# Two-layer transformer trunk with sparse-attention mixers and gated feed-forward blocks

A Trainium2 kernel in Tile, and a series of changes to it. Each change is traced through the code, then its result is given.

The kernel runs 256 tokens of width 1024 through an even mixer, a gated feed-forward block, an odd mixer and a second feed-forward block, then a final norm. `Weights` streams float32 weight tiles over the sync queue and splits each into an F32R `hi` and `lo` half on the scalar and vector engines. `project` and `residual` accumulate three matmuls per weight slice in PSUM banks. The eight banks are shared by the tags `mm` (4), `s` (2) and `tp` (2). Tile derives the semaphores and slot waits from the reads and writes, and `pin` (`tc.keep_in_program_order`) fixes the issue order of chosen instructions.

## The inputs

The reference program's inputs, by name, type and shape:

~~~text
x: float32 [1, 256, 1024]
norm_mix: float32 [2, 1024]
norm_ffn: float32 [2, 1024]
norm_final: float32 [1024]
ev_w_in: float32 [1, 1024, 3048]
ev_kv_gain: float32 [1, 128]
ev_w_uk: float32 [1, 8, 64, 128]
ev_w_uv: float32 [1, 8, 128, 64]
ev_lambda: float32 [1, 4, 64]
ev_subln: float32 [1, 128]
ev_w_out: float32 [1, 1024, 1024]
od_w_in: float32 [1, 1024, 2608]
od_cmp_pe: float32 [1, 2, 32, 64]
od_cmp_w1: float32 [1, 2, 2048, 128]
od_cmp_w2: float32 [1, 2, 128, 64]
od_w_out: float32 [1, 1024, 1024]
ffn_w_gate: float32 [2, 1024, 2816]
ffn_w_up: float32 [2, 1024, 2816]
ffn_w_down: float32 [2, 2816, 1024]
~~~

## The kernel

This version passes the check below. Parts that the changes do not touch are left out, as marked.

~~~python
import math
import numpy as np
import concourse.bass as bass
from concourse import mybir
F32 = mybir.dt.float32
F32R = mybir.dt.float32r
BF16 = mybir.dt.bfloat16
AF = mybir.ActivationFunctionType
ALU = mybir.AluOpType
AX = mybir.AxisListType
PSUM = bass.MemoryType.PSUM
D = 1024
T = 256
P = 128
NT = T // P
KD = D // P
DFF = 2816
KF = DFF // P
EPS = 1e-6
NEG = -1e30
TAKEN = -3e38
TOPK = 64
WARM = 9
EV_CHUNKS = [328, 416, 384, 384, 512, 512, 512]
OD_CHUNKS = [304, 256, 512, 512, 512, 512]
FF_CHUNKS = [256] * 11
WCOLS = 1024
def in_tiles(chunks):
    return [(2, w) for w in chunks for _ in range(KD // 2)]
def ff_kk(w):
    return WCOLS // w
def layer_tiles(chunks):
    tiles = in_tiles(chunks) + [(1, D)] * KD
    for w in FF_CHUNKS:
        tiles += [(ff_kk(w), w)] * (2 * KD // ff_kk(w))
    return tiles + [(1, D)] * KF
C_ID = 0
C_MASK = C_ID + P
C_ROPE = C_MASK + T
ROPE_W = 64 + 64 + 32 + 32
C_CMP = C_ROPE + NT * ROPE_W
C_BM = C_CMP + NT * 16
C_END = C_BM + 8
LEAD_W = EV_CHUNKS[0]
LEAD = [(0,), (1,), (2, 3), (4, 5), (6, 7)]
def lead_cols(ks):
    return (KD if ks[0] == 0 else 0) + len(ks) * (T + LEAD_W)
V_MIX0, V_FFN0, V_MIX1, V_FFN1, V_FIN = (i * D for i in range(5))
V_KV = 5 * D
V_SUB = V_KV + P
V_LAM = V_SUB + P
V_END = V_LAM + 256
W1_N = 2 * 16 * P
W2_O = W1_N
PE_O = W2_O + 3 * 64
CW_N = PE_O + 32
class Weights:
    def __init__(self, tc, pool, rpool, lead, flats, specs, ahead, bufs, spare):
        self.tc, self.pool, self.rpool, self.ahead, self.bufs, self.spare = tc, pool, rpool, ahead, bufs, spare
        self.queue = [(None, 2, LEAD_W) for _ in lead]
        self.raw = list(lead)
        for flat, tiles in zip(flats, specs):
            off = 0
            for kk, w in tiles:
                n = kk * w
                self.queue.append((flat[off : off + P * n].rearrange("(p c) -> p c", p=P), kk, w))
                off += P * n
        self.ready = []
        self.used = 0
    def load(self, upto):
        while len(self.raw) < min(upto, len(self.queue)):
            src, kk, w = self.queue[len(self.raw)]
            raw = self.spare(len(self.raw)) or self.rpool.tile([P, WCOLS], F32, tag="raw", bufs=self.bufs[0], name="w_raw")
            self.tc.keep_in_program_order(self.tc.nc.sync.dma_start(raw[:, : kk * w], src))
            self.raw.append([raw[:, : kk * w]])
    def prepare(self, upto, behind=False):
        nc = self.tc.nc
        while len(self.ready) < min(upto, len(self.queue)):
            i = len(self.ready)
            self.load(i + 1)
            raw = self.raw[i]
            self.raw[i] = None
            _, kk, w = self.queue[i]
            n = kk * w
            hi = self.pool.tile([P, WCOLS], F32R, tag="hi", bufs=self.bufs[1], name="w_hi")
            lo = self.pool.tile([P, WCOLS], F32R, tag="lo", bufs=self.bufs[1], name="w_lo")
            o = 0
            for part in raw:
                c = slice(o, o + part.shape[-1])
                act = nc.scalar.activation(hi[:, c], part, AF.Copy)
                if behind:
                    self.tc.keep_in_program_order(act)
                nc.vector.tensor_sub(lo[:, c], part, hi[:, c])
                o = c.stop
            self.ready.append((hi[:, :n].rearrange("p (k c) -> p k c", k=kk), lo[:, :n].rearrange("p (k c) -> p k c", k=kk)))
    def next(self, hold=1):
        i = self.used
        self.used += 1
        self.prepare(i + 1 + max(0, self.ahead - (hold - 1)))
        got = self.ready[i]
        self.ready[i] = None
        return got
def trunk(tc, x, lead, w0, w1, sm0, cw, vec, cst, out, dbg=None):
    nc = tc.nc
    V, A, G, TE = nc.vector, nc.scalar, nc.gpsimd, nc.tensor
    from contextlib import ExitStack
    ctx = ExitStack()
    base = ctx.enter_context(tc.tile_pool(name="base", bufs=1, side="right"))
    rpool = ctx.enter_context(tc.tile_pool(name="rpool", bufs=1, side="right"))
    ap = ctx.enter_context(tc.tile_pool(name="acts", bufs=1, side="right"))
    wpool = ctx.enter_context(tc.tile_pool(name="wpool", bufs=1, side="left"))
    wide_pool = ctx.enter_context(tc.tile_pool(name="widep", bufs=1, side="left"))
    psum = ctx.enter_context(tc.tile_pool(name="psum", bufs=1, space=PSUM))
    def mm_bank(name):
        return psum.tile([P, 512], F32, tag="mm", bufs=4, name=name)
    def s_bank(name):
        return psum.tile([P, 512], F32, tag="s", bufs=2, name=name)
    def t_bank(name):
        return psum.tile([P, 512], F32, tag="tp", bufs=2, name=name)
    def nat(name):
        return ap.tile([P, 512], F32, tag="nat", bufs=4, name=name)
    tiles = [layer_tiles(EV_CHUNKS), layer_tiles(OD_CHUNKS)]
    def spare(i):
        lead = 0 if i < len(tiles[0]) else 5
        i -= len(tiles[0]) if lead else 0
        n = sum(KD // 2 for _ in (EV_CHUNKS, OD_CHUNKS)[bool(lead)])
        if i % 5 == 4 and lead <= i < n - 2:
            return ap.tile([P, D], F32, tag="gain", bufs=1, name="w_raw")
        return None
    lead_pool = tc.tile_pool(name="leadp", bufs=1, side="left", reuse_waits="tile")
    lp_ = lead_pool.__enter__()
    pieces = []
    off = 0
    for i, ks in enumerate(LEAD):
        n = lead_cols(ks)
        pieces.append((ks, lp_.tile([P, n], F32, tag=f"lead{i}", name="lead"), lead[off : off + P * n].rearrange("(p c) -> p c", p=P)))
        off += P * n
    lead_x, lead_w = [None] * KD, [[] for _ in range(KD // 2)]
    gcol = pieces[0][1][:, :KD]
    lead_pairs = [None] + [tile[:, : 2 * T] for _, tile, _ in pieces[2:]]
    for ks, tile, _ in pieces:
        o = KD if ks[0] == 0 else 0
        for j, k in enumerate(ks):
            lead_x[k] = tile[:, o + j * T : o + (j + 1) * T]
        o += len(ks) * T
        lead_w[ks[0] // 2].append(tile[:, o : o + len(ks) * LEAD_W])
    W = Weights(tc, wpool, rpool, lead_w, [w0, w1], [tiles[0][KD // 2 :], tiles[1]], ahead=4, bufs=(4, 7), spare=spare)
    xs = [base.tile([P, D], F32, tag=f"x{t}", name=f"x{t}") for t in range(NT)]
    con = base.tile([P, C_END], F32, tag="con", name="con")
    small = base.tile([P, V_END - V_KV], F32, tag="small", name="small")
    gains = {}
    def new_gain(off):
        gains[off] = ap.tile([P, D], F32, tag="gain", bufs=1, name="gain")
    def load_gain(off, q, c=slice(0, D)):
        return q.dma_start(gains[off][:, c], vec[off + c.start : off + c.stop].partition_broadcast(P))
    def gain(off):
        new_gain(off)
        tc.keep_in_program_order(load_gain(off, nc.sync))
    half_pow = base.tile([P, 8], F32, tag="half", name="half")
    V.memset(half_pow, -0.5)
    A.activation(half_pow[:, 7:8], half_pow[:, 6:7], AF.Copy)
    pin = tc.keep_in_program_order
    one = base.tile([P, 1], F32, tag="one", name="one")
    V.memset(one, 1.0)
    warm = ap.tile([P, 512], BF16, tag="sq", bufs=2, name="warm")
    V.memset(warm, 0.0)
    wb = s_bank("warm_ps")
    for i in range(WARM):
        TE.matmul(wb, warm[:, :P], warm, start=i == 0, stop=i == WARM - 1)
    def load_x(t, h):
        c = slice(512 * h, 512 * h + 512)
        pin(nc.sync.dma_start(xs[t][:, c], x[t * P : (t + 1) * P, c]))
    for _, tile, src in pieces:
        pin(nc.sync.dma_start(tile, src))
    W.load(KD // 2 + 1)
    pin(nc.sync.dma_start(con, cst))
    W.load(KD // 2 + 3)
    pin(nc.sync.dma_start(small, vec[V_KV:V_END].partition_broadcast(P)))
    W.load(KD // 2 + 6)
    ident = con[:, C_ID : C_ID + P]
    def mask(t):
        return con[:, C_MASK + (1 - t) * P : C_MASK + T]
    def tab(t, d):
        o = C_ROPE + t * ROPE_W + (0 if d == 64 else 128)
        return con[:, o : o + d], con[:, o + d : o + 2 * d]
    def evac(dst, src):
        A.activation(dst, src, AF.Copy)
    def rsqrt_eps(dst, ms):
        n = dst.shape[-1]
        V.tensor_scalar(dst, ms, EPS, None, op0=ALU.add)
        G.tensor_tensor(dst, dst, half_pow[:, :n], op=ALU.pow)
    def rsqrt_sum(dst, ms):
        V.tensor_scalar(dst, ms[:, 0:1], ms[:, 1:2], EPS, op0=ALU.add, op1=ALU.add)
        G.tensor_tensor(dst, dst, half_pow[:, :1], op=ALU.pow)
    def small_tile(n, tag, bufs=4):
        return ap.tile([P, n], F32, tag=tag, bufs=bufs, name=tag)
    def new_aT(pool):
        return [[pool.tile([P, KD, P], F32R, tag="aT", bufs=2 * NT, name="aT") for _ in range(2)] for _ in range(NT)]
    def new_wide():
        w = wide_pool.tile([P, KD, 2, T], F32R, tag="aW", name="aW")
        return w, [[w[:, :, z, t * P : (t + 1) * P] for z in range(2)] for t in range(NT)]
    def split(hi, lo, src):
        A.activation(hi, src, AF.Copy)
        V.tensor_sub(lo, src, hi)
    def split_T(dst, k0, src, n, behind=False):
        pt = t_bank("pt_a").rearrange("p (k c) -> p k c", k=4)
        for i in range(n):
            mmi = TE.transpose(pt[:, i], src[:, i * P : (i + 1) * P], ident)
            if behind:
                pin(mmi)
        split(dst[0][:, k0 : k0 + n], dst[1][:, k0 : k0 + n], pt[:, :n])
    class Norm:
        def __init__(self, goff):
            self.goff = goff
            self.wide, self.aT = new_wide()
            self.rs = [small_tile(1, "rs") for _ in range(NT)]
            self.last = None
            self.ms = [None] * NT
        def finish(self):
            if self.last is not None:
                split_T(self.aT[NT - 1], 4, self.last, 4, behind=True)
                self.last = None
        def half(self, t, h):
            c = slice(512 * h, 512 * h + 512)
            xg = nat("xg")
            V.tensor_mul(xg, xs[t][:, c], gains[self.goff][:, c])
            if (t, h) == (NT - 1, 1):
                self.last = xg
            else:
                split_T(self.aT[t], 4 * h, xg, 4)
            self.square(t, h)
        def square(self, t, h):
            c = slice(512 * h, 512 * h + 512)
            if h == 0:
                self.ms[t] = small_tile(2, "ms2")
            ms = self.ms[t]
            sq = ap.tile([P, 512], BF16, tag="sq", bufs=2, name="sq")
            pin(A.activation(sq, xs[t][:, c], AF.Square, scale=1.0 / math.sqrt(D), accum_out=ms[:, h : h + 1]))
            if h == 1:
                rsqrt_sum(self.rs[t], ms)
    class First:
        def __init__(self):
            self.wide, self.aT = new_wide()
            self.rs = [small_tile(1, "rs") for _ in range(NT)]
        def part(self, k):
            g = gcol[:, k : k + 1]
            pin(A.activation(self.wide[:, k, 0], lead_x[k], AF.Copy, scale=g))
            V.scalar_tensor_tensor(self.wide[:, k, 1], lead_x[k], g, self.wide[:, k, 0], op0=ALU.mult, op1=ALU.subtract)
        def squares(self, t):
            for i in range(2):
                k = 4 * t + 2 * i
                sq = xs[t][:, 512 * i : 512 * i + 512]
                if k >= 2:
                    pin(A.activation(sq, lead_pairs[k // 2], AF.Square, scale=1.0 / math.sqrt(D)))
                else:
                    for j in range(2):
                        pin(A.activation(sq[:, j * T : (j + 1) * T], lead_x[k + j], AF.Square, scale=1.0 / math.sqrt(D)))
            s = xs[t][:, :512]
            V.tensor_add(s, s, xs[t][:, 512:])
            if t:
                V.tensor_add(s, s, xs[0][:, :512])
                V.tensor_add(s[:, :T], s[:, :T], s[:, T:])
        def finish(self):
            pm = t_bank("ps_ms")
            for t in range(NT):
                pin(TE.matmul(pm[:, t : t + 1], xs[1][:, t * P : (t + 1) * P], one, start=True, stop=True))
            for t in range(NT):
                rsqrt_eps(self.rs[t], pm[:, t : t + 1])
    class Final:
        def __init__(self):
            self.ms = [small_tile(2, "ms2") for _ in range(NT)]
            self.y = [[nat("y") for _ in range(2)] for _ in range(NT)]
        def half(self, t, h):
            ms = self.ms[t]
            c = slice(512 * h, 512 * h + 512)
            sq = ap.tile([P, 512], BF16, tag="sq", bufs=2, name="sq")
            A.activation(sq, xs[t][:, c], AF.Square, scale=1.0 / math.sqrt(D), accum_out=ms[:, h : h + 1])
            V.tensor_mul(self.y[t][h], xs[t][:, c], gains[V_FIN][:, c])
            if h == 1:
                rf = small_tile(1, "ms")
                rsqrt_sum(rf, ms)
                for h in range(2):
                    c = slice(512 * h, 512 * h + 512)
                    y = self.y[t][h]
                    if h == 0:
                        A.activation(y, y, AF.Copy, scale=rf)
                    else:
                        V.tensor_scalar(y, y, rf, None, op0=ALU.mult)
                    (A, nc.sync)[h].dma_start(out[t * P : (t + 1) * P, c], y)
    def mm3(ps, act, k, wh, wl, start, stop):
        TE.matmul(ps, act[0][:, k], wh, start=start, stop=False)
        TE.matmul(ps, act[0][:, k], wl, start=False, stop=False)
        TE.matmul(ps, act[1][:, k], wh, start=False, stop=stop)
    def project(aT, w, amid=None, bank=mm_bank):
        kk = 2
        n = KD // kk
        ps = [bank("ps_in") for _ in range(NT)]
        for g in range(n):
            wh, wl = W.next()
            for i in range(kk):
                for t in range(NT):
                    mm3(ps[t][:, :w], aT[t], g * kk + i, wh[:, i], wl[:, i], g == 0 and i == 0, g == n - 1 and i == kk - 1)
            if amid and g == n // 2 - 1:
                amid()
        return ps
    def residual(act, nk, tail, nxt, rs=None, amid=None):
        ps = [[mm_bank("ps_out") for _ in range(2)] for _ in range(NT)]
        def one(t, h, k, wt):
            c = slice(512 * h, 512 * h + 512)
            mm3(ps[t][h], act[t], k, wt[0][:, 0, c], wt[1][:, 0, c], k == 0, k == nk - 1)
        for k in range(nk - tail):
            wt = W.next()
# ... lines 313 to 315 left out
        last = [W.next(hold=tail) for _ in range(tail)]
        if amid:
            order = [(0, 0, 0, tail), (0, 1, 0, tail // 2), (1, 0, 0, tail), (0, 1, tail // 2, tail), (1, 1, 0, tail)]
        elif isinstance(nxt, Final):
            order = [(t, h, 0, tail) for t, h in ((0, 0), (0, 1), (1, 0), (1, 1))]
        else:
            order = [(t, h, 0, tail) for t, h in ((0, 0), (1, 0), (0, 1), (1, 1))]
        for t, h, k0, k1 in order:
            c = slice(512 * h, 512 * h + 512)
            for k in range(k0, k1):
                one(t, h, nk - tail + k, last[k])
            if amid:
                amid()
                amid = lambda: None
            if k1 < tail:
                continue
            if t == NT - 1 and h == 1:
                W.prepare(W.used + 2)
            if rs is None:
                V.tensor_add(xs[t][:, c], ps[t][h], xs[t][:, c])
            else:
                V.scalar_tensor_tensor(xs[t][:, c], ps[t][h], rs[t], xs[t][:, c], op0=ALU.mult, op1=ALU.add)
            nxt.half(t, h)
    def rope(pool, dst, src, rs, t, nb, d):
        cos, sin = tab(t, d)
        h = d // 2
        b = pool.tile([P, 512], F32, tag="rope_b", bufs=2, name="rope_b")[:, : nb * d].rearrange("p (b d) -> p b d", b=nb)
        V.scalar_tensor_tensor(dst, src, rs, cos.unsqueeze(1).broadcast_to([P, nb, d]), op0=ALU.mult, op1=ALU.mult)
        for o, s in ((0, h), (h, 0)):
            V.scalar_tensor_tensor(
                b[:, :, o : o + h], src[:, :, s : s + h], rs, sin[:, o : o + h].unsqueeze(1).broadcast_to([P, nb, h]), op0=ALU.mult, op1=ALU.mult
            )
        V.tensor_add(dst, dst, b)
    def softmax_terms(pool, s, m, scale, bias, e, den, n):
        V.tensor_tensor_reduce(e, s, m, -scale, 3e38, ALU.add, ALU.min, bias)
        A.activation(e, e, AF.Exp, scale=-1.0, bias=bias, accum_out=den)
    def ffn(nm, goff):
        wide, rs = nm.wide, nm.rs
        gain(goff)
        nxt = Final() if goff == V_FIN else Norm(goff)
        with tc.tile_pool(name="ffn", bufs=1, side="left", reuse_waits="tile") as fp:
            hh = fp.tile([P, KF, T], F32R, tag="hh", name="hT_hi")
            hl = fp.tile([P, KF, T], F32R, tag="hl", name="hT_lo")
            ones = fp.tile([P, P], F32, tag="ones", name="ones")
            G.memset(ones, 1.0)
            rB = fp.tile([P, T], F32, tag="rB", name="rB")
            def spread():
                dg = nat("dg")
                pb = t_bank("ps_r")
                for t in range(NT):
                    c = slice(t * P, (t + 1) * P)
                    V.tensor_scalar(dg[:, c], ident, rs[t], None, op0=ALU.mult)
                    TE.matmul(pb[:, c], ones, dg[:, c], start=True, stop=True)
                evac(rB, pb[:, :T])
            f0 = 0
            for w in FF_CHUNKS:
                kk = ff_kk(w)
                nf = w // P
                gp = [mm_bank("ps_g") for _ in range(nf)]
                up = [s_bank("ps_u") for _ in range(nf)]
                for dst in (gp, up):
                    for g in range(KD // kk):
                        wh, wl = W.next()
                        for i in range(kk):
                            k = g * kk + i
                            for f in range(nf):
                                c = slice(f * P, (f + 1) * P)
                                TE.matmul(dst[f], wh[:, i, c], wide[:, k].rearrange("p z q -> p (z q)"), start=k == 0, stop=False)
                                TE.matmul(dst[f][:, :T], wl[:, i, c], wide[:, k, 0], start=False, stop=k == KD - 1)
                        nm.finish()
                    if dst is gp and f0 == 0:
                        spread()
                for f in range(nf):
                    sg = fp.tile([P, T], F32, tag="sg", bufs=3, name="sg")
                    hn = fp.tile([P, T], F32, tag="hn", bufs=3, name="hn")
                    evac(sg, gp[f][:, T:])
                    V.tensor_add(sg, gp[f][:, :T], sg)
                    V.tensor_mul(sg, sg, rB)
                    A.activation(sg, sg, AF.Silu)
                    evac(hn, up[f][:, T:])
                    V.tensor_add(hn, up[f][:, :T], hn)
                    V.tensor_mul(hn, hn, sg)
                    split(hh[:, f0 + f], hl[:, f0 + f], hn)
                f0 += nf
            hT = [[z[:, :, t * P : (t + 1) * P] for z in (hh, hl)] for t in range(NT)]
            residual(hT, KF, 3, nxt, rs)
        return nxt
    def even_mixer(nm, goff):
        aT, rs = nm.aT, nm.rs
        with tc.tile_pool(name="even", bufs=1, side="left", reuse_waits="tile") as pool:
            def early(name):
                return pool.tile([P, D], F32, tag="aT", bufs=2 * NT, name=name)
            sm = early("sm0")
            ukT, uv = sm[:, :512], sm[:, 512:]
            lp = pool.tile([P, 2, 64], F32, tag="lam_p", name="lam_p")
            l2 = pool.tile([P, 2], F32, tag="lam_2", name="lam_2")
            nlam = pool.tile([P, 1], F32, tag="nlam", name="nlam")
            subg = pool.tile([P, P], F32, tag="subg", name="subg")
            iTs = [early("iT").rearrange("p (k c) -> p k c", c=T) for _ in range(2)]
            iw_ = early("iw").rearrange("p (a t c) -> p a t c", a=2, t=NT)
            wv = [pool.tile([P, 8], F32, tag=f"wv{t}", name="wv") for t in range(NT)]
            ckvT = pool.tile([P, T], F32, tag="ckvT", name="ckvT")
            kT = pool.tile([P, 8, T], F32, tag="kT", name="kT")
            qT = pool.tile([P, 8, T], F32, tag="qT", name="qT")
            vA = pool.tile([P, NT, 512], F32, tag="vA", name="vA")
            ikT = [iTs[0][:, 2], iTs[0][:, 3]]
            for par in range(2):
                G.memset(ikT[par][64 * (1 - par) : 64 * (1 - par) + 64], 0.0)
            kbT = [pool.tile([P, 4, T], F32, tag=f"kbT{m}", name="kbT") for m in range(2)]
            for m in range(2):
                G.memset(kbT[m][64 * (1 - m) : 64 * (1 - m) + 64], 0.0)
            ps0 = project(aT, EV_CHUNKS[0], bank=s_bank)
            def indexer_heads(ps):
                for t in range(NT):
                    n0 = nat("n0")
                    rope(pool, n0[:, 64:384].rearrange("p (b d) -> p b d", d=64), ps[t][:, :320].rearrange("p (b d) -> p b d", d=64), rs[t], t, 5, 64)
                    V.tensor_scalar(wv[t], ps[t][:, 320:328], rs[t], 8 ** -0.5, op0=ALU.mult, op1=ALU.mult)
                    V.tensor_copy(n0[:, 0:64], n0[:, 64:128])
                    pt = t_bank("pt_i").rearrange("p (k c) -> p k c", k=4)
                    for i in range(3):
                        TE.transpose(pt[:, i], n0[:, i * P : (i + 1) * P], ident)
                    evac(iTs[0][:, 0:2, t * P : (t + 1) * P], pt[:, 1:3])
                    for par in range(2):
                        r = slice(64 * par, 64 * par + 64)
                        evac(ikT[par][r, t * P : (t + 1) * P], pt[r, 0])
            def amid():
                nm.finish()
                indexer_heads(ps0)
                W.ahead = 6
            W.ahead = 2
            ps = project(aT, EV_CHUNKS[1], amid)
            tc.keep_in_program_order(nc.sync.dma_start(sm, sm0))
            for t in range(NT):
# ... lines 449 to 451 left out
                ck = pool.tile([P, P], F32, tag="ck", bufs=2, name="ck")
                sq = pool.tile([P, P], F32, tag="ck", bufs=2, name="cksq")
                A.activation(ck, ps[t][:, 256:384], AF.Copy, scale=rs[t])
                rope(pool, n1[:, 384:416].unsqueeze(1), ps[t][:, 384:416].unsqueeze(1), rs[t], t, 1, 32)
                ms = small_tile(1, "ms")
                A.activation(sq, ck, AF.Square, scale=1.0 / math.sqrt(P), accum_out=ms)
                r2 = small_tile(1, "r2")
                rsqrt_eps(r2, ms)
                V.scalar_tensor_tensor(n1[:, 256:384], ck, r2, small[:, :P], op0=ALU.mult, op1=ALU.mult)
                pt = t_bank("pt_c").rearrange("p (k c) -> p k c", k=4)
                for i in range(3):
                    TE.transpose(pt[:, i], n1[:, i * P : (i + 1) * P], ident)
# ... lines 464 to 470 left out
            A.activation(l2, l2, AF.Exp)
            lam_init = 0.8 - 0.6 * math.exp(-0.3 * 0)
            V.tensor_scalar(nlam, l2[:, 1:2], l2[:, 0:1], -lam_init, op0=ALU.subtract, op1=ALU.add)
            V.tensor_scalar(subg, small[:, V_SUB - V_KV : V_SUB - V_KV + P], 1.0 - lam_init, None, op0=ALU.mult)
            addm = []
            for t in range(NT):
# ... lines 477 to 479 left out
                for h0 in range(0, 8, g):
                    sb = s_bank("ps_i").rearrange("p (g s) -> p g s", g=g)
                    for i in range(g):
                        h = h0 + i
                        TE.matmul(sb[:, i], iTs[h // 4][:, h // 2 % 2, t * P : (t + 1) * P], ikT[h % 2][:, :ns], start=True, stop=True)
                    rel = pool.tile([P, 512], F32, tag="e", bufs=3, name="rel").rearrange("p (g s) -> p g s", g=g)
                    A.activation(rel, sb, AF.Relu, scale=64 ** -0.5)
# ... lines 487 to 496 left out
                am = pool.tile([P, T], F32, tag="am", bufs=2, name="am")[:, :ns]
# ... lines 498 to 525 left out
            def terms(t, sb, m, scale, den, bias):
                ns = P * (t + 1)
                g = 512 // ns
                e = pool.tile([P, 512], F32, tag="e", bufs=3, name="e").rearrange("p (g s) -> p g s", g=g)
                for i in range(g):
                    softmax_terms(pool, sb[:, i], m, scale, bias[:, i : i + 1], e[:, i], den[:, i : i + 1], ns)
                return e
            def transposed(t, e, g):
                nst = t + 1
                pt = t_bank("pt_p").rearrange("p (g k c) -> p g k c", k=nst, c=P)
                for i in range(g):
                    for st in range(nst):
                        TE.transpose(pt[:, i, st], e[:, i, st * P : (st + 1) * P], ident)
                pT = pool.tile([P, 512], F32, tag="pT", bufs=5, name="pT").rearrange("p (g k c) -> p g k c", k=nst, c=P)
                evac(pT[:, :g], pt[:, :g])
                return pT
# ... lines 542 to 572 left out
            qbT = pool.tile([P, 4, T], F32, tag="qbT", name="qbT")
            vb = pool.tile([P, NT, 512], F32, tag="vb", name="vb")
# ... lines 575 to 593 left out
            for t in range(NT):
# ... lines 595 to 598 left out
                od = pool.tile([P, 512], F32, tag="o", bufs=3, name="o_b")
                for h0 in range(0, 4, g):
# ... lines 601 to 612 left out
                    pd = pool.tile([P, 512], F32, tag="pd", bufs=1, name="pd").rearrange("p (h s) -> p h s", h=g)
# ... lines 614 to 623 left out
                    for i in range(g):
                        c = slice((h0 + i) * P, (h0 + i + 1) * P)
                        V.tensor_scalar(od[:, c], ob[:, i], rd[0][:, i : i + 1], None, op0=ALU.mult)
                        sq = pool.tile([P, P], F32, tag="ck", bufs=2, name="obsq")
# ... lines 628 to 639 left out
    def odd_mixer(nm, goff):
        aT, rs = nm.aT, nm.rs
        with tc.tile_pool(name="odd", bufs=1, side="left", reuse_waits="tile") as pool:
            def early(name):
                return pool.tile([P, D], F32, tag="aT", bufs=2 * NT, name=name)
            cws = pool.tile([P, CW_N - W1_N], F32, tag="cw", name="cw")
# ... lines 646 to 648 left out
            gates = [pool.tile([P, 2, 8, 3], F32, tag=f"gates{t}", name="gates") for t in range(NT)]
            kcs = pool.tile([P, 4, 2, 16], F32R, tag="kcs", name="kcs")
            vbd = pool.tile([P, 2, 8, 64], F32, tag="vbd", name="vbd")
            fls = []
            cw1 = []
            for v in range(2):
                F = early("F").rearrange("p (g c) -> p g c", g=4)
# ... lines 656 to 659 left out
                cw1.append(pool.tile([P, 2 * D], F32, tag="pT", bufs=2, name="cw1"))
# ... lines 661 to 698 left out
            def compress():
# ... lines 700 to 718 left out
                hk = pool.tile([P, 64], F32, tag="hk", name="hk")
# ... lines 720 to 736 left out
            def stacked(src, n, name):
                sk = pool.tile([P, 4, 2, 64], F32R, tag="stk", bufs=2, name="stk")[:, :n]
                split(sk[:, :, 0], sk[:, :, 1], src)
                pt = t_bank(name).rearrange("p (k c) -> p k c", k=4)
                for i in range(n):
                    TE.transpose(pt[:, i], sk[:, i].rearrange("p z d -> p (z d)").bitcast(F32), ident)
                return pt
            for gp in range(2):
                qS = [pool.tile([P, 8, P], F32R, tag="qS", bufs=4, name="qS") for _ in range(NT)]
                kS = pool.tile([P, 2, 2, T], F32R, tag="kS", bufs=2, name="kS")
                kX = pool.tile([P, 2, 2, T], F32R, tag="kX", bufs=2, name="kX")
                vv = pool.tile([P, NT, 256], F32, tag="vv", bufs=2, name="vv")
# ... lines 749 to 770 left out
                sc = pool.tile([P, NT, 8, 16], F32, tag="sc", bufs=1, name="sc")
# ... lines 772 to 789 left out
                cT = pool.tile([P, T], F32, tag="cT", bufs=1, name="cT")
                evac(cT, pt[:, :T])
                cTs = [cT[:, t * P : (t + 1) * P] for t in range(NT)]
                for t in range(NT):
# ... lines 794 to 797 left out
                    for par in range(2):
                        pT = pool.tile([P, 2 * D], F32, tag="pT", bufs=2, name="pT")[:, : 2 * nst * 512].rearrange("p (b k j c) -> p b k j c", b=2, k=nst, j=4)
                        pTs.append(pT)
                        for j0 in range(0, 4, g):
                            sb = s_bank("ps_s").rearrange("p (g b s) -> p g b s", g=g, b=2)
                            e = pool.tile([P, 512], F32, tag="e", bufs=3, name="e").rearrange("p (g b s) -> p g b s", g=g, b=2)
                            den = small_tile(4, "den")
                            bias = small_tile(4, "bias")
                            for i in range(g):
                                h = 2 * (j0 + i) + par
                                for z, kz in enumerate((kS, kX)):
                                    mmi = TE.matmul(sb[:, i], qS[t][:, h], kz[:, par, :, :ns], start=z == 0, stop=z == 1)
                                    if z or i:
                                        pin(mmi)
                            for i in range(g):
                                for b in range(2):
# ... lines 814 to 819 left out
                            for i in range(g):
                                for b in range(2):
                                    z = 2 * i + b
                                    V.tensor_scalar(e[:, i, b], e[:, i, b], den[:, z : z + 1], None, op0=ALU.mult)
                            pt = t_bank("pt_p").rearrange("p (g b k c) -> p g b k c", g=g, b=2, c=P)
                            for i in range(g):
                                for b in range(2):
                                    for st in range(nst):
                                        TE.transpose(pt[:, i, b, st], e[:, i, b, st * P : (st + 1) * P], ident)
                            if t:
                                evac(pT[:, :, :, j0], pt[:, 0])
                            else:
                                evac(pT[:, :, 0, j0 : j0 + 2].rearrange("p b j c -> p j b c"), pt[:, :, :, 0])
                    ob = t_bank("ps_o")
                    for j in range(4):
                        mmi = TE.matmul(ob[:, j * P : (j + 1) * P], vbd[:, gp, 2 * j : 2 * j + 2].rearrange("p a d -> p (a d)"), cTs[t], start=j == 0, stop=False, skip_group_check=True)
                        if j:
                            pin(mmi)
                    for st in range(nst):
                        for b in range(2):
                            for par in range(2):
                                c = b * P + 64 * par
                                last = st == nst - 1 and b == 1
                                pin(TE.matmul(ob[64 * par : 64 * par + 64], vv[:, st, c : c + 64], pTs[par][:, b, st].rearrange("p j c -> p (j c)"), start=False, stop=last, skip_group_check=True))
                    o4 = ob.rearrange("p (k c) -> p k c", k=4)
                    split(oT[t][0][:, 4 * gp : 4 * gp + 4], oT[t][1][:, 4 * gp : 4 * gp + 4], o4)
            gain(goff)
            nxt = Norm(goff)
            residual(oT, KD, 4, nxt, amid=lambda: None)
        return nxt
    first = First()
    for g in range(KD // 2):
        for k in (2 * g, 2 * g + 1):
            first.part(k)
        W.prepare(g + 1, behind=True)
    for t in range(NT):
        W.prepare(KD // 2 + 1 + t, behind=True)
        first.squares(t)
    lead_pool.__exit__(None, None, None)
    n = even_mixer(first, V_FFN0)
    n = ffn(n, V_MIX1)
    n = odd_mixer(n, V_FFN1)
    ffn(n, V_FIN)
    ctx.close()
def even_columns():
    r = lambda a, n: list(range(a, a + n))
    qn, qr, ckv, kr, iq, ik, iw, qb = 0, 512, 768, 896, 928, 1440, 1504, 1512
    cols = r(ik, 64) + r(iq, 256) + r(iw, 8) + r(iq + 256, 256) + r(ckv, 128) + r(kr, 32)
    for h in range(8):
        cols += r(qn + h * 64, 64) + r(qr + h * 32, 32)
    return np.array(cols + r(qb, 1536))
def odd_heads(gp):
    return [4 * (2 * gp + par) + j for j in range(4) for par in range(2)]
def odd_columns():
    r = lambda a, n: list(range(a, a + n))
    cols = [2560 + 3 * h + b for gp in range(2) for h in odd_heads(gp) for b in range(3)]
    cols += r(1024, 512)
    for gp in range(2):
        for h in odd_heads(gp):
            cols += r(h * 64, 64)
        for o in (1536, 2048, 1792, 2304):
            cols += r(o + gp * 128, 128)
    return np.array(cols)
def odd_rows():
    return np.array([h * 64 + d for gp in range(2) for h in odd_heads(gp) for d in range(64)])
def pack(parts, w, c0, width, kk):
    for k in range(0, w.shape[0], kk * P):
        parts.append(w[k : k + kk * P, c0 : c0 + width].reshape(kk, P, width).transpose(1, 0, 2).reshape(-1))
def layer_stream(w_in, chunks, w_out, gate, up, down):
    parts = []
# ... lines 890 to 901 left out
def constants():
    c = np.zeros((P, C_END), np.float32)
    i = np.arange(P)
    c[:, C_ID : C_ID + P] = np.eye(P)
    c[:, C_MASK + P : C_MASK + T] = np.where(i[None, :] > i[:, None], NEG, 0.0)
    for t in range(NT):
        pos = np.arange(t * P, (t + 1) * P, dtype=np.float32)
        o = C_ROPE + t * ROPE_W
        for d in (64, 32):
            inv = (10000.0 ** (-np.arange(0, d, 2) / d)).astype(np.float32)
            ang = pos[:, None] * inv[None, :]
            c[:, o : o + d] = np.concatenate([np.cos(ang), np.cos(ang)], axis=1)
            c[:, o + d : o + 2 * d] = np.concatenate([-np.sin(ang), np.sin(ang)], axis=1)
# ... lines 915 to 959 left out
def kernel(**inputs):
# ... lines 961 to 965 left out
    for name, a in host_layout(inputs).items():
        a = np.ascontiguousarray(a)
        arrays[f"in_{name}"] = a
        args[name] = nc.dram_tensor(f"in_{name}", a.shape, mybir.dt.from_np(a.dtype), kind="ExternalInput").ap()
    args["out"] = nc.dram_tensor("out_0", (T, D), F32, kind="ExternalOutput").ap()
# ... lines 971 to 975 left out
~~~

## The check

Each version is built for the chip and then run in the instruction-level simulator with its race detector on. The run must end, and the outputs must be finite and agree with the reference within bounds. A version can fail by a data race (a PSUM bank conflict among them), a semaphore race, a deadlock, NaN or inf, wrong values, a read of memory that it has not written, or a refusal by the build. The simulator fills memory that was never written with NaN and refuses most reads of bytes that still belong to an earlier tile. Tile gives a tile its slot at its first write; tiles of one tag take their slots in the order in which the code first writes them, while other ready work may be reordered; a deadlock over slots is found when the kernel is built.

## Change 1, to the kernel above

~~~diff
--- before.py
+++ after.py
@@ -21,6 +21,7 @@
 TAKEN = -3e38
 TOPK = 64
 WARM = 9
+KEEP = 8
 EV_CHUNKS = [328, 416, 384, 384, 512, 512, 512]
 OD_CHUNKS = [304, 256, 512, 512, 512, 512]
 FF_CHUNKS = [256] * 11
@@ -42,7 +43,7 @@
 C_BM = C_CMP + NT * 16
 C_END = C_BM + 8
 LEAD_W = EV_CHUNKS[0]
-LEAD = [(0,), (1,), (2, 3), (4, 5), (6, 7)]
+LEAD = [(0,), (1,), (2,), (3,), (4, 5), (6, 7)]
 def lead_cols(ks):
     return (KD if ks[0] == 0 else 0) + len(ks) * (T + LEAD_W)
 V_MIX0, V_FFN0, V_MIX1, V_FFN1, V_FIN = (i * D for i in range(5))
@@ -73,7 +74,7 @@
             raw = self.spare(len(self.raw)) or self.rpool.tile([P, WCOLS], F32, tag="raw", bufs=self.bufs[0], name="w_raw")
             self.tc.keep_in_program_order(self.tc.nc.sync.dma_start(raw[:, : kk * w], src))
             self.raw.append([raw[:, : kk * w]])
-    def prepare(self, upto, behind=False):
+    def prepare(self, upto, behind=False, before=None):
         nc = self.tc.nc
         while len(self.ready) < min(upto, len(self.queue)):
             i = len(self.ready)
@@ -85,7 +86,9 @@
             hi = self.pool.tile([P, WCOLS], F32R, tag="hi", bufs=self.bufs[1], name="w_hi")
             lo = self.pool.tile([P, WCOLS], F32R, tag="lo", bufs=self.bufs[1], name="w_lo")
             o = 0
-            for part in raw:
+            for j, part in enumerate(raw):
+                if before:
+                    before(j, len(raw))
                 c = slice(o, o + part.shape[-1])
                 act = nc.scalar.activation(hi[:, c], part, AF.Copy)
                 if behind:
@@ -137,7 +140,6 @@
         off += P * n
     lead_x, lead_w = [None] * KD, [[] for _ in range(KD // 2)]
     gcol = pieces[0][1][:, :KD]
-    lead_pairs = [None] + [tile[:, : 2 * T] for _, tile, _ in pieces[2:]]
     for ks, tile, _ in pieces:
         o = KD if ks[0] == 0 else 0
         for j, k in enumerate(ks):
@@ -164,9 +166,11 @@
     V.memset(one, 1.0)
     warm = ap.tile([P, 512], BF16, tag="sq", bufs=2, name="warm")
     V.memset(warm, 0.0)
-    wb = s_bank("warm_ps")
-    for i in range(WARM):
-        TE.matmul(wb, warm[:, :P], warm, start=i == 0, stop=i == WARM - 1)
+    def zeros(n):
+        wb = t_bank("warm_ps")
+        for i in range(n):
+            pin(TE.matmul(wb, warm[:, :P], warm, start=i == 0, stop=i == n - 1))
+    zeros(WARM)
     def load_x(t, h):
         c = slice(512 * h, 512 * h + 512)
         pin(nc.sync.dma_start(xs[t][:, c], x[t * P : (t + 1) * P, c]))
@@ -250,8 +254,9 @@
             for i in range(2):
                 k = 4 * t + 2 * i
                 sq = xs[t][:, 512 * i : 512 * i + 512]
-                if k >= 2:
-                    pin(A.activation(sq, lead_pairs[k // 2], AF.Square, scale=1.0 / math.sqrt(D)))
+                if (k, k + 1) in LEAD:
+                    both = pieces[LEAD.index((k, k + 1))][1][:, : 2 * T]
+                    pin(A.activation(sq, both, AF.Square, scale=1.0 / math.sqrt(D)))
                 else:
                     for j in range(2):
                         pin(A.activation(sq[:, j * T : (j + 1) * T], lead_x[k + j], AF.Square, scale=1.0 / math.sqrt(D)))
@@ -291,7 +296,7 @@
         TE.matmul(ps, act[0][:, k], wh, start=start, stop=False)
         TE.matmul(ps, act[0][:, k], wl, start=False, stop=False)
         TE.matmul(ps, act[1][:, k], wh, start=False, stop=stop)
-    def project(aT, w, amid=None, bank=mm_bank):
+    def project(aT, w, amid=None, bank=mm_bank, keep=0):
         kk = 2
         n = KD // kk
         ps = [bank("ps_in") for _ in range(NT)]
@@ -299,7 +304,12 @@
             wh, wl = W.next()
             for i in range(kk):
                 for t in range(NT):
-                    mm3(ps[t][:, :w], aT[t], g * kk + i, wh[:, i], wl[:, i], g == 0 and i == 0, g == n - 1 and i == kk - 1)
+                    done = mm3(ps[t][:, :w], aT[t], g * kk + i, wh[:, i], wl[:, i], g == 0 and i == 0, g == n - 1 and i == kk - 1)
+                    if False:
+                        for mmi in done:
+                            pin(mmi)
+            if keep and g == 0:
+                zeros(keep)
             if amid and g == n // 2 - 1:
                 amid()
         return ps
@@ -424,7 +434,7 @@
             kbT = [pool.tile([P, 4, T], F32, tag=f"kbT{m}", name="kbT") for m in range(2)]
             for m in range(2):
                 G.memset(kbT[m][64 * (1 - m) : 64 * (1 - m) + 64], 0.0)
-            ps0 = project(aT, EV_CHUNKS[0], bank=s_bank)
+            ps0 = project(aT, EV_CHUNKS[0], bank=s_bank, keep=KEEP)
             def indexer_heads(ps):
                 for t in range(NT):
                     n0 = nat("n0")
@@ -849,9 +859,10 @@
         return nxt
     first = First()
     for g in range(KD // 2):
-        for k in (2 * g, 2 * g + 1):
-            first.part(k)
-        W.prepare(g + 1, behind=True)
+        def before(j, n):
+            for k in range(2 * g + 2 * j // n, 2 * g + 2 * (j + 1) // n):
+                first.part(k)
+        W.prepare(g + 1, behind=True, before=before)
     for t in range(NT):
         W.prepare(KD // 2 + 1 + t, behind=True)
         first.squares(t)
~~~

The change splits the third lead piece, interleaves `first.part` with `prepare`, and repeats the `warm` matmuls, now pinned in a `t_bank` tile, inside the first `project`, whose own matmuls stay unpinned. Two things are to be checked: whether every `warm_ps` tile gets and gives back a `tp` slot without blocking later `t_bank` tiles, and whether each slice of `lead_x` and `lead_w` matches the new `LEAD` pieces.

Tag `tp` has `bufs=2`. `zeros(WARM)` writes nine matmuls into one `warm_ps`, and `zeros(keep)` writes eight into another; `keep` is nonzero only for `ps0`, and `g == 0` comes once. No line reads either tile, so each slot returns after its last matmul. Each is pinned as it is traced. Ahead of the second group the code traces the 12 unpinned matmuls of `g == 0`, which need `wide` for k = 0 and 1, the first weight pair and two `s` banks. None needs a later `t_bank` tile, so `ps_ms` and `pt_i` get slots. A starting matmul clears the written-bits of only its own 2 KiB bank (the Trainium skill, "PSUM — Partial Sum Buffer"), and the open `ps_in` sums lie in `s` banks.

`lead_cols` gives 592, 584, 584, 584, 1168 and 1168 columns. `lead_w[0]` and `lead_w[1]` hold two slices of 328, the others one of 656, so each fills `n = 656`. `before` calls k = 2g, then 2g + 1, for two slices, and both for one. `squares` reads pairs only for k = 4 and 6, whose x columns start at 0.

Verdict: it passes the check.

Result: the version passed the check.

## Change 2, on top of change 1

This one passes the check and is taken as given; a later change starts from it.

~~~diff
--- before.py
+++ after.py
@@ -293,9 +293,11 @@
                         V.tensor_scalar(y, y, rf, None, op0=ALU.mult)
                     (A, nc.sync)[h].dma_start(out[t * P : (t + 1) * P, c], y)
     def mm3(ps, act, k, wh, wl, start, stop):
-        TE.matmul(ps, act[0][:, k], wh, start=start, stop=False)
-        TE.matmul(ps, act[0][:, k], wl, start=False, stop=False)
-        TE.matmul(ps, act[1][:, k], wh, start=False, stop=stop)
+        return [
+            TE.matmul(ps, act[0][:, k], wh, start=start, stop=False),
+            TE.matmul(ps, act[0][:, k], wl, start=False, stop=False),
+            TE.matmul(ps, act[1][:, k], wh, start=False, stop=stop),
+        ]
     def project(aT, w, amid=None, bank=mm_bank, keep=0):
         kk = 2
         n = KD // kk
@@ -304,10 +306,7 @@
             wh, wl = W.next()
             for i in range(kk):
                 for t in range(NT):
-                    done = mm3(ps[t][:, :w], aT[t], g * kk + i, wh[:, i], wl[:, i], g == 0 and i == 0, g == n - 1 and i == kk - 1)
-                    if False:
-                        for mmi in done:
-                            pin(mmi)
+                    mm3(ps[t][:, :w], aT[t], g * kk + i, wh[:, i], wl[:, i], g == 0 and i == 0, g == n - 1 and i == kk - 1)
             if keep and g == 0:
                 zeros(keep)
             if amid and g == n // 2 - 1:
~~~

## Change 3, on top of change 1

~~~diff
--- before.py
+++ after.py
@@ -21,7 +21,7 @@
 TAKEN = -3e38
 TOPK = 64
 WARM = 9
-KEEP = 8
+KEEP = 6
 EV_CHUNKS = [328, 416, 384, 384, 512, 512, 512]
 OD_CHUNKS = [304, 256, 512, 512, 512, 512]
 FF_CHUNKS = [256] * 11
@@ -250,16 +250,12 @@
             g = gcol[:, k : k + 1]
             pin(A.activation(self.wide[:, k, 0], lead_x[k], AF.Copy, scale=g))
             V.scalar_tensor_tensor(self.wide[:, k, 1], lead_x[k], g, self.wide[:, k, 0], op0=ALU.mult, op1=ALU.subtract)
-        def squares(self, t):
-            for i in range(2):
-                k = 4 * t + 2 * i
-                sq = xs[t][:, 512 * i : 512 * i + 512]
-                if (k, k + 1) in LEAD:
-                    both = pieces[LEAD.index((k, k + 1))][1][:, : 2 * T]
-                    pin(A.activation(sq, both, AF.Square, scale=1.0 / math.sqrt(D)))
-                else:
-                    for j in range(2):
-                        pin(A.activation(sq[:, j * T : (j + 1) * T], lead_x[k + j], AF.Square, scale=1.0 / math.sqrt(D)))
+        def square(self, ks):
+            k = ks[0]
+            sq = xs[k // 4][:, k % 4 * T : (k % 4 + len(ks)) * T]
+            src = lead_x[k] if len(ks) == 1 else pieces[LEAD.index(ks)][1][:, : len(ks) * T]
+            pin(A.activation(sq, src, AF.Square, scale=1.0 / math.sqrt(D)))
+        def sums(self, t):
             s = xs[t][:, :512]
             V.tensor_add(s, s, xs[t][:, 512:])
             if t:
@@ -304,10 +300,7 @@
             wh, wl = W.next()
             for i in range(kk):
                 for t in range(NT):
-                    done = mm3(ps[t][:, :w], aT[t], g * kk + i, wh[:, i], wl[:, i], g == 0 and i == 0, g == n - 1 and i == kk - 1)
-                    if False:
-                        for mmi in done:
-                            pin(mmi)
+                    mm3(ps[t][:, :w], aT[t], g * kk + i, wh[:, i], wl[:, i], g == 0 and i == 0, g == n - 1 and i == kk - 1)
             if keep and g == 0:
                 zeros(keep)
             if amid and g == n // 2 - 1:
@@ -863,9 +856,14 @@
             for k in range(2 * g + 2 * j // n, 2 * g + 2 * (j + 1) // n):
                 first.part(k)
         W.prepare(g + 1, behind=True, before=before)
+        if g == 0:
+            first.square((0,))
+            first.square((1,))
     for t in range(NT):
         W.prepare(KD // 2 + 1 + t, behind=True)
-        first.squares(t)
+        for ks in LEAD[2:4] if t == 0 else LEAD[4:]:
+            first.square(ks)
+        first.sums(t)
     lead_pool.__exit__(None, None, None)
     n = even_mixer(first, V_FFN0)
     n = ffn(n, V_MIX1)
~~~

The change replaces `First.squares` by a per-piece `square` and a separate `sums`, issues the squares of the first two pieces after the first weight split, lowers `KEEP` to 6, and drops a dead loop. Two things are to be checked: whether every column of `xs[t]` that `sums` reads has been written by a `square` before it, and whether each `square` reads exactly its piece's x columns before `lead_pool` closes.

`square` writes `xs[k // 4]` from column `k % 4 * T`, with T = 256. Pieces `(0,)` and `(1,)` fill columns 0 to 511 of `xs[0]` and are traced at `g == 0`. `LEAD[2:4]` is `(2,)` and `(3,)`, which fill 512 to 1023 before `sums(0)` adds the halves. `LEAD[4:]` is `(4, 5)` and `(6, 7)`, which fill both halves of `xs[1]` before `sums(1)`. All 1024 columns of each tile are therefore written ahead of the vector adds, and Tile orders those reads behind the scalar writes.

A single piece reads `lead_x[k]`, 256 columns, which for k = 0 starts at 8, past `gcol`. A pair reads the first 512 columns of its tile, and its x starts at 0 because `ks[0]` is not 0. The two early squares read pieces that `first.part(0)` and `first.part(1)` have already read on the same engine, so the pinned order gains no new wait. Every `square` is traced before `lead_pool.__exit__`, so each lead tile's release counts it.

`zeros(6)` still starts at `i == 0` and stops at `i == 5`; the dropped loop traced nothing.

Verdict: it passes the check.

Result: the version passed the check.

## Change 4, on top of change 2

~~~diff
--- before.py
+++ after.py
@@ -166,8 +166,8 @@
     V.memset(one, 1.0)
     warm = ap.tile([P, 512], BF16, tag="sq", bufs=2, name="warm")
     V.memset(warm, 0.0)
+    wb = t_bank("warm_ps")
     def zeros(n):
-        wb = t_bank("warm_ps")
         for i in range(n):
             pin(TE.matmul(wb, warm[:, :P], warm, start=i == 0, stop=i == n - 1))
     zeros(WARM)
@@ -306,7 +306,10 @@
             wh, wl = W.next()
             for i in range(kk):
                 for t in range(NT):
-                    mm3(ps[t][:, :w], aT[t], g * kk + i, wh[:, i], wl[:, i], g == 0 and i == 0, g == n - 1 and i == kk - 1)
+                    done = mm3(ps[t][:, :w], aT[t], g * kk + i, wh[:, i], wl[:, i], g == 0 and i == 0, g == n - 1 and i == kk - 1)
+                    if False:
+                        for mmi in done:
+                            pin(mmi)
             if keep and g == 0:
                 zeros(keep)
             if amid and g == n // 2 - 1:
~~~

The change creates the `warm_ps` tile once, outside `zeros`, so that both calls of `zeros` write one `wb`, and puts a never-taken pinning loop back into `project`. Two things are to be checked: whether `wb` can hold its `tp` slot from the first `zeros` to the last without starving another `t_bank` tile, and whether the second group's `start` may safely overwrite the first group's result in `wb`.

`wb` takes one of the two `tp` slots at the first matmul of `zeros(WARM)` and keeps it until the last of the eight matmuls of `zeros(keep)`. Between the two calls the code traces no `t_bank` tile: `First.part` and `squares` use none, and `project` for `ps0` writes `s` banks. The second group is traced behind the 12 unpinned matmuls of `g == 0`, whose operands are `wide`, the first weight pair and those banks. None of these waits for a `tp` slot, so `wb` is given back whatever the other slot holds. `ps_ms`, traced in the second projection, and `pt_i` after it can use the other slot and then both.

`wb` is [P, 512] F32, one whole bank, and no line reads it. At `i == 0` the second group carries `start`, which clears that bank's bits and overwrites its data (the Trainium skill, "PSUM — Partial Sum Buffer"). The first group's zeros are not needed, and the `ps_in` sums are in other banks. Both groups come from one engine and are pinned as traced.

The loop under `if False` traces nothing, so `project` issues its matmuls unpinned.

Verdict: it passes the check.

Result: the version passed the check.
